# A change to a kernel

A Trainium2 kernel in Tile. Each change is traced through the code before it is run; then its result is given, and at the end why.

## The inputs

From the reference program:

~~~python
D_MODEL = 1024
BATCH = 1
SEQ = 1024
DEPTH = 1
DEC_BATCH = 1
DEC_SEQ = 1024
PAST_LEN = 128
HEAD_DIM = 64
N_HEADS = 8
N_KV = 2
GROUP = N_HEADS // N_KV
ATT_WIDTH = N_HEADS * HEAD_DIM
KV_WIDTH = N_KV * HEAD_DIM
GM_HEADS = 8
GM_HD = 64
GM_WIDTH = GM_HEADS * GM_HD
MIX_WIDTH = ATT_WIDTH + GM_WIDTH
IN_WIDTH = ATT_WIDTH + 2 * KV_WIDTH + 2 * GM_WIDTH
BLK = 128
WINDOW = 128
CHUNK = 128
N_BUCKETS = 32
MAX_DIST = 128
D_FF = int(math.ceil(8 * D_MODEL / 3 / 256) * 256)
EPS = 1e-6
NEG = -1e30
kernel_name = "hymba_style_window_gqa_gmlp_encoder"
_drawn_inputs = setup_inputs
def setup_inputs(seed: int = 0) -> dict:
    key = jax.random.key(seed)
    ks = jax.random.split(key, 20)
    f = jnp.float32
    nrm = lambda k, shape, s: jax.random.normal(k, shape, f) * s
    L = DEPTH
    return {
        "x_prompt": nrm(ks[0], (BATCH, SEQ, D_MODEL), 1.0),
        "x_sample": nrm(ks[1], (DEC_BATCH, DEC_SEQ, D_MODEL), 1.0),
        "rel_bias_table": nrm(ks[2], (N_BUCKETS, N_HEADS), 0.5),
        "norm1": 1.0 + nrm(ks[3], (L, D_MODEL), 0.05),
        "w_in": nrm(ks[4], (L, D_MODEL, IN_WIDTH), D_MODEL ** -0.5),
        "q_gain": 1.0 + nrm(ks[5], (L, HEAD_DIM), 0.05),
        "k_gain": 1.0 + nrm(ks[6], (L, HEAD_DIM), 0.05),
        "sink": nrm(ks[7], (L, N_HEADS), 0.5),
        "v_gain": 1.0 + nrm(ks[8], (L, GM_WIDTH), 0.05),
        "w_s": nrm(ks[9], (L, GM_HEADS, CHUNK, CHUNK), CHUNK ** -0.5),
        "b_s": 1.0 + nrm(ks[10], (L, GM_HEADS, CHUNK), 0.1),
        "attn_out_gain": 1.0 + nrm(ks[11], (L, ATT_WIDTH), 0.05),
        "gmlp_out_gain": 1.0 + nrm(ks[12], (L, GM_WIDTH), 0.05),
        "w_o": nrm(ks[13], (L, MIX_WIDTH, D_MODEL), MIX_WIDTH ** -0.5),
        "norm2": 1.0 + nrm(ks[14], (L, D_MODEL), 0.05),
        "w_gate": nrm(ks[15], (L, D_MODEL, D_FF), D_MODEL ** -0.5),
        "w_up": nrm(ks[16], (L, D_MODEL, D_FF), D_MODEL ** -0.5),
        "w_down": nrm(ks[17], (L, D_FF, D_MODEL), D_FF ** -0.5),
    }
def setup_inputs(seed=0):
    import zlib
    import numpy as np
    out = dict(_drawn_inputs(seed))
    spreads = {}
    factors = {'sink': 64.0, 'v_gain': 3.129, 'b_s': 3.565}
    for name, (base, spread) in spreads.items():
        noise = np.random.default_rng([zlib.crc32(name.encode()), seed]).standard_normal(out[name].shape)
        drawn = base * np.exp(spread * noise) if base else spread * noise
        out[name] = __import__('jax').numpy.asarray(drawn.astype(out[name].dtype))
    for name, factor in factors.items():
        out[name] = (out[name] * factor).astype(out[name].dtype)
    return out
~~~

## The kernel

This version passes the check below. Parts that the changes do not touch are left out, as marked.

~~~python
import math
from contextlib import ExitStack
import concourse.bass as bass
import concourse.tile as tile
from concourse import mybir
from concourse.masks import make_identity
from concourse._compat import with_exitstack
F32 = mybir.dt.float32
F32R = mybir.dt.float32r
F16 = mybir.dt.float16
AF = mybir.ActivationFunctionType
ALU = mybir.AluOpType
AX = mybir.AxisListType
P = 128
D = 1024
KD = D // P
NT = 16
TS = 8
NH = 8
NKV = 2
HD = 64
AW = 512
GW = 512
NF = 22
EPS = 1e-6
NEG = -1e30
SINK_CLAMP = 80.0
SQRT_2_PI = math.sqrt(2.0 / math.pi)
GROUP = 4
NFILL = 3
PT_L = (0, 3)
PG = 1
MIX_UP = 256.0
WO2_AT = (7, 10, 11, 13)
WO_LD = (5, 7, 10, 11)
WO_AT = (6, 8, 11, 12)
WO_NORM = 16384.0
H_NORM = 256.0
W_NORM = 16384.0
QK_UP = 4.0
QK_SC = QK_UP * QK_UP * math.sqrt(HD)
A_NORM = 16384.0
AT = dict(
    loadx=-43.881, xhi=-33.043, xlo=-30.276, rsum=-29.644, rpow=-29.313, proj=-23.505, pstep=0.544, evac=0.058, qksum=-15.892,
    scale=-12.631, turnq=-12.312, hi=-10.517, lo=-7.619, sc=0.192, tr=3.624, trd=4.116, pv=2.327, ex=2.811,
    norm=6.71, norm2=11.259, finish=17.507, finish_pow=17.97, finish2=40.676, gmf=-26.818, gmstep=2.858, ld_gv=-5.686, st1=1.728,
    ld_gu=21.124, sp_gv=-2.88, sp_gu=25.516, gvstep=0.02, gustep=0.288, st2=11.369,
)
DT = dict(
    ms0=-8.0, ms1=-7.5, mx0=-13.949, mx1=-11.679, xr0=-11.199, xr1=-7.545, ta=-5.743, tb=-3.638, tc=1.886, nu=8.268, nt=8.797, h0=10.459,
    p0=13, h1=14.83, p1=15.401, raw0=45.957, raw1=54.748, prep=52.704, preps=0.249, tl=57.369, tls=0.412, tk=58.051,
    tks=0.597, ul=64.811, uls=0.974, uk=67.481, uks=0.956,
)
TW = {
# ... lines 55 to 79 left out
):
    nc = tc.nc
    cp = ctx.enter_context(tc.tile_pool(name="cp", bufs=1))
    sm = ctx.enter_context(tc.tile_pool(name="sm", bufs=4))
    big = ctx.enter_context(tc.tile_pool(name="big", bufs=4))
    k4p = ctx.enter_context(tc.tile_pool(name="k4p", bufs=1))
    psm = ctx.enter_context(tc.tile_pool(name="psm", bufs=4, space=bass.MemoryType.PSUM))
    psx = ctx.enter_context(tc.tile_pool(name="psx", bufs=4, space=bass.MemoryType.PSUM))
    dr = ctx.enter_context(tc.tile_pool(name="dr", bufs=1, space=bass.MemoryType.DRAM))
    slots = {"L": 12, "M": 8, "XL": 3, "XN": 3, "S": 9}
    def k4(tag, name, shape=(P, D), dt=F32):
        return k4p.tile(list(shape), dt, tag=tag, name=name, bufs=slots[tag])
    def h16(name, shape=(P, KD, 512), dt=F32R):
        return big.tile(list(shape), dt, tag="h16", name=name)
    def backwards(ap):
        parts, (step, n) = ap.ap
        return bass.AP(tensor=ap.tensor, offset=ap.offset + (n - 1) * step, ap=[list(parts), [-step, n]])
    def small(name, w, bufs=2, dt=F32):
        return sm.tile([P, w], dt, tag=f"s_{name}", name=name, bufs=bufs)
    def mm(name, shape):
        return psm.tile(list(shape), F32, tag="mm", name=name)
    def xx(name, shape):
        return psx.tile(list(shape), F32, tag="xx", name=name)
    def split(hi, lo, src):
        nc.scalar.copy(hi, src)
        nc.vector.tensor_sub(lo, src, hi.bitcast(F32))
    def split16(hi, lo, src):
        nc.scalar.copy(hi, src)
        nc.vector.tensor_sub(lo, src, hi)
    def split_gain(hi, lo, src, gain):
        nc.scalar.mul(hi, src, gain)
        nc.vector.scalar_tensor_tensor(lo, src, gain, hi.bitcast(F32), ALU.mult, ALU.subtract)
    def split_gain16(hi, lo, src, gain):
        nc.scalar.mul(hi, src, gain)
        nc.vector.scalar_tensor_tensor(lo, src, gain, hi, ALU.mult, ALU.subtract)
    load = nc.sync.dma_start
    store = nc.sync.dma_start
    ident = cp.tile([P, P], F32, name="ident")
    make_identity(nc, ident)
    nhalf = cp.tile([P, 16], F32, name="nhalf")
    nc.gpsimd.memset(nhalf, -0.5)
    pm = cp.tile([P, 2], F32, name="pm")
    nc.gpsimd.memset(pm[:, 0:1], -0.5)
    nc.gpsimd.memset(pm[:, 1:2], 0.5)
    onec = cp.tile([P, P], F32, name="onec")
    nc.gpsimd.memset(onec, 1.0)
    cst = cp.tile([P, 3 * KD + 2 * NH + 2], F32, name="cst")
    nc.sync.dma_start(cst, consts)
    g1s, gos, n2g = (cst[:, n * KD : (n + 1) * KD] for n in range(3))
    sks, bss = (cst[:, 3 * KD + n * NH : 3 * KD + (n + 1) * NH] for n in range(2))
    qks = cst[:, 3 * KD + 2 * NH : 3 * KD + 2 * NH + 2]
    n2s = cp.tile([P, KD], F32, name="n2s")
    qkc = cp.tile([P, 16], F32, name="qkc")
# ... lines 133 to 136 left out
    nc.tensor.matmul(ps_qk, onec, qk2, start=True, stop=True)
# ... lines 138 to 149 left out
    skc = cp.tile([P, NH], F32, name="skc")
    nc.vector.tensor_scalar(skc, sks, -1.0, SINK_CLAMP, ALU.mult, ALU.add)
    def rsqrt_mean(name, ms, w, eps, up=1.0):
        t = small(name + "_e", w)
        if up == 1.0:
            nc.vector.tensor_scalar_add(t, ms, eps)
        else:
            nc.vector.tensor_scalar(t, ms, eps, up**-2, ALU.add, ALU.mult)
        r = small(name + "_r", w)
        nc.gpsimd.tensor_tensor(r, t, nhalf[:, :w], ALU.pow)
        return r
    mix_a = [dr.tile([P, AW], F32, name=f"mix_a{t}") for t in range(NT)]
    mix_g = [dr.tile([P, GW], F32, name=f"mix_g{t}") for t in range(NT)]
    x1_d = [dr.tile([P, D], F32, name=f"x1_d{t}") for t in range(NT)]
    t_d = [[dr.tile([P, 4, 512], F32, name=f"t_d{s}_{i}") for i in range(7)] for s in range(2)]
    act_d = [dr.tile([P, NF // 2, 2, 512], F32, name=f"act_d{i}") for i in range(7)]
    row_d = dr.tile([NH, 512], F32, name="row_d")
    rstd_all = cp.tile([P, NT], F32, name="rstd_all")
    rstd1 = [rstd_all[:, t : t + 1] for t in range(NT)]
    w_in_v = w_in.rearrange("(k p) c -> p k c", p=P)
# ... lines 170 to 172 left out
    hT = {}
    xst = {}
    def load_x(t):
        st = k4("XL", f"xs{t}", (P, KD, P))
        load(st, xT[t])
        xst[t] = st
    def split_x_hi(t):
        hi = k4("S", f"xh{t}", (P, KD, P), F32R)
        nc.scalar.copy(hi, xst[t])
        xst[t] = (xst[t], hi)
    def split_x_lo(t, eng=nc.vector):
        st, hi = xst.pop(t)
        lo = k4("S", f"xl{t}", (P, KD, P), F32R)
        eng.tensor_sub(lo, st, hi.bitcast(F32))
        hT[t] = lambda k: (hi[:, k, :], lo[:, k, :])
    def split_x(t):
        load_x(t)
        split_x_hi(t)
        split_x_lo(t)
    xms = {}
    xns = {}
    def rstd1_load(t, tag="XN"):
        xns[t] = k4(tag, f"xn{t}")
        load(xns[t], xn[t])
    def rstd1_sum(t):
        if t not in xns:
            rstd1_load(t)
        xt = xns.pop(t)
        xms[t] = small("x_ms", 1)
        nc.scalar.activation(xt, xt, AF.Square, scale=1.0 / 32.0, accum_out=xms[t])
    def rstd1_pow(t):
        e = small("x_e", 1)
        nc.vector.tensor_scalar_add(e, xms.pop(t), EPS)
        nc.gpsimd.tensor_tensor(rstd1[t], e, nhalf[:, :1], ALU.pow)
    def mm3(ps, x, w_hi, w_lo, first, last):
        xh, xl = x
        nc.tensor.matmul(ps, xh, w_hi, start=first, stop=False)
        nc.tensor.matmul(ps, xh, w_lo, start=False, stop=False)
        nc.tensor.matmul(ps, xl, w_hi, start=False, stop=last)
    def load_wq(k):
        st = k4("XN", f"wq{k}", (P, AW))
        load(st, w_in_v[:, k, 0:AW])
        split_gain(wq_hi[:, k, :], wq_lo[:, k, :], st, g1s[:, k : k + 1])
    def load_wkv(k0):
        st = k4("XN", f"wkv{k0}", (P, 4, 256))
        load(st, w_in_v[:, k0 : k0 + 4, AW : AW + 256])
        for j in range(4):
            k = k0 + j
            split_gain(wkv[:, 0, k, :], wkv[:, 1, k, :], st[:, j, :], g1s[:, k : k + 1])
    tabs = cp.tile([NKV * 16 + 1, NH], F32, name="tabs")
# ... lines 223 to 225 left out
    for k in range(KD):
# ... lines 227 to 242 left out
        if k == 2:
            ps_row = xx("ps_row", [NH, 512])
            nc.tensor.matmul(ps_row, tabs, oh, start=True, stop=True)
            rows = k4("S", "rows", (NH, 512))
            nc.vector.tensor_scalar_mul(rows, ps_row, bias_sc[0:NH])
            nc.gpsimd.dma_start(row_d, rows)
    for t in range(GROUP):
        hT[t] = lambda k, t=t: (his[k // 2][:, k % 2, t, :], los[k // 2][:, k % 2, t, :])
    for k0 in (0, 4):
        load_wkv(k0)
    for t in range(GROUP):
        rstd1_load(t, "L")
    bias = h16("bias", (P, NH, 384), F32)
    load(bias, bass.AP(tensor=row_d.tensor, offset=row_d.offset + 1, ap=[[1, P], [512, NH], [1, 384]]))
    junk = k4("S", "junk", (P, KD, P))
    vss = cp.tile([P, 2], F32, name="vss")
    nc.gpsimd.memset(vss, 0.0)
    nc.scalar.activation(junk, wkv[:, 0, :, P:256].bitcast(F32), AF.Square, accum_out=vss[:, 0:1])
    ps_v = xx("ps_v", [P, 2])
    nc.tensor.matmul(ps_v, onec, vss, start=True, stop=True)
    vtot = cp.tile([P, 1], F32, name="vtot")
    nc.vector.tensor_scalar_add(vtot, ps_v[:, 0:1], 1e-37)
    sv = cp.tile([P, 1], F32, name="sv")
    epsv = cp.tile([P, 1], F32, name="epsv")
    nc.gpsimd.tensor_tensor(sv, vtot, nhalf[:, :1], ALU.pow)
    nc.vector.tensor_scalar_mul(sv, sv, 512.0)
    nc.vector.tensor_scalar_min(epsv, sv, 1e18)
    nc.vector.tensor_mul(epsv, epsv, epsv)
    nc.vector.tensor_scalar_mul(epsv, epsv, EPS * MIX_UP**-2)
    kT = {}
    vS = {}
    def seq_tiles(s):
        kT[s] = k4("L", f"k{s}", (P, 2, TS * P), F16)
        vS[s] = k4("L", f"v{s}", (P, TS, 2, P), F16)
    qT = {}
    live = {}
    def proj_pieces(t):
        if t < GROUP:
            pq = pq0[t]
        else:
            pq = mm(f"pq{t}", [P, AW])
            for k in range(KD):
                mm3(pq, hT[t](k), wq_hi[:, k, :], wq_lo[:, k, :], k == 0, k == KD - 1)
                yield
        r1 = rstd1[t]
        qk = k4("S", f"qk{t}")
        nc.scalar.mul(
            qk[:, 0:AW].rearrange("p (j v d) -> p v j d", v=NKV, d=HD),
            pq.rearrange("p (v j d) -> p v j d", v=NKV, d=HD),
            r1,
        )
        pkv = (xx if t < GROUP else mm)(f"pkv{t}", [P, 256])
        live[t] = [qk, pkv]
        rs = small("rs", 1)
        nc.vector.tensor_mul(rs, r1, sv)
        live[t].append(rs)
        for k in range(KD):
            mm3(pkv, hT[t](k), wkv[:, 0, k, :], wkv[:, 1, k, :], k == 0, k == KD - 1)
            if k % 2:
                yield
    def proj_evac(t):
        s, i = divmod(t, TS)
        qk, pkv, rs = live[t]
        nc.scalar.mul(
            qk[:, AW : AW + P], pkv[:, 0:P], rstd1[t]
        )
        nc.scalar.mul(vS[s][:, i, 0, :], pkv[:, P:256], rs)
        sq = k4("XN", f"sq{t}")
        live[t].append(sq)
        nc.scalar.activation(sq[:, 0:640], qk[:, 0:640], AF.Square)
    def qk_sum(t):
        s, i = divmod(t, TS)
        qk, pkv, rs, sq = live[t]
        nc.vector.scalar_tensor_tensor(
            vS[s][:, i, 1, :], pkv[:, P:256], rs, vS[s][:, i, 0, :], ALU.mult, ALU.subtract
        )
        ss = small("qk_ss", 10)
        nc.vector.tensor_reduce(ss, sq[:, 0:640].rearrange("p (h d) -> p h d", d=HD), AX.X, ALU.add)
        live[t] = (qk, rsqrt_mean("qk", ss, 10, EPS * HD, 8.0))
    def qk_scale(t):
        qk, rqk = live[t]
        qd = qk[:, 0:640].rearrange("p (h d) -> p h d", d=HD)
        nc.vector.tensor_tensor(qd, qd, rqk[:, :, None].to_broadcast([P, 10, HD]), ALU.mult)
    def qk_turn(t):
        qk = live[t][0]
        pk = mm(f"pk{t}", [P, P])
        nc.tensor.transpose(pk, qk[:, AW:640], ident)
        pt = mm(f"pt{t}", [P, NH // 2, P])
        for j in range(NH // 2):
            nc.tensor.transpose(pt[:, j, :], qk[:, j * P : (j + 1) * P], ident)
        live[t] = (pk, pt)
    def qk_hi(t):
        s, i = divmod(t, TS)
        pk, pt = live[t]
        nc.scalar.mul(kT[s][:, 0, i * P : (i + 1) * P], pk, kgn)
        qT[t] = k4("S", f"qt{t}", (P, 2, NH // 2, P), F16)
        nc.scalar.mul(qT[t][:, 0], pt, qgn)
    def qk_lo(t):
        s, i = divmod(t, TS)
        pk, pt = live.pop(t)
        ks = slice(i * P, (i + 1) * P)
        nc.vector.scalar_tensor_tensor(
            kT[s][:, 1, ks], pk, kgn, kT[s][:, 0, ks], ALU.mult, ALU.subtract
        )
        nc.vector.scalar_tensor_tensor(
            qT[t][:, 1], pt, qgn, qT[t][:, 0], ALU.mult, ALU.subtract
        )
    ra_all = cp.tile([P, NT], F32, name="ra_all")
    class Attn:
        def __init__(self, t):
            self.t = t
            self.s, self.i = divmod(t, TS)
            self.lo_b, hi_b = max(self.i - 1, 0), min(self.i + 1, TS - 1)
            self.nb = hi_b - self.lo_b + 1
            self.W = self.nb * P
            self.off = (self.lo_b - self.i + 1) * P
            self.mn = small("mx", NH)
            self.sums = small("sums", NH)
            self.prs, self.pTs, self.phs = {}, {}, {}
# ... lines 362 to 384 left out
        def exps(self, hp):
            W = self.W
            sc = self.prs[hp]
            for v in range(NKV):
# ... lines 389 to 396 left out
                )
        def norm(self):
            self.e = e = small("ab", NH)
            nc.vector.tensor_tensor(e, self.mn, skc, ALU.min)
            nc.vector.tensor_add(e, e, sks)
            nc.scalar.activation(e, e, AF.Exp)
        def norm2(self):
            self.f = small("f", NH)
            nc.vector.tensor_add(self.e, self.sums, self.e)
            nc.vector.reciprocal(self.f, self.e)
        def turn(self, hp):
            W = self.W
            sc = self.prs.pop(hp)
            ph = k4("M", f"ph{self.t}_{hp}", (P, 2, 2, W), F16)
            nc.scalar.copy(ph[:, 0], sc[:, :, :W])
            nc.vector.tensor_sub(ph[:, 1], sc[:, :, :W], ph[:, 0])
            self.phs[hp] = ph
        def turn_dma(self, hp):
            ph, W = self.phs.pop(hp), self.W
            pT = k4("L" if hp in PT_L else "M", f"pT{self.t}_{hp}", (P, 2, 2, W), F16)
            dst = pT.rearrange("p c j (b q) -> p (c j b) q", q=P)
            load(dst, ph.rearrange("p c j w -> p (c j w)"), transpose=True)
            for v in range(NKV):
                self.pTs[v * GROUP + hp] = pT[:, :, v]
        def pv(self, h):
            if h == 0:
                self.po = mm(f"po{self.t}", [P, NH, HD])
            pT = self.pTs.pop(h)
            v = h // 4
            for b in range(self.nb):
                vh = vS[self.s][:, self.lo_b + b, 0, v * HD : (v + 1) * HD]
                vl = vS[self.s][:, self.lo_b + b, 1, v * HD : (v + 1) * HD]
                bs = slice(b * P, (b + 1) * P)
                nc.tensor.matmul(self.po[:, h, :], pT[:, 0, bs], vh, start=b == 0, stop=False)
                nc.tensor.matmul(self.po[:, h, :], pT[:, 0, bs], vl, start=False, stop=False)
                nc.tensor.matmul(self.po[:, h, :], pT[:, 1, bs], vh, start=False, stop=b == self.nb - 1)
        def finish(self):
            self.o = o = k4("L", f"o{self.t}", (P, 2, AW))
            nc.vector.tensor_tensor(
                o[:, 0].rearrange("p (h d) -> p h d", h=NH),
                self.po,
                self.f[:, :, None].to_broadcast([P, NH, HD]),
                ALU.mult,
            )
            self.ms = small("a_ms", 1)
            nc.scalar.activation(o[:, 1], o[:, 0], AF.Square, scale=1.0 / math.sqrt(AW), accum_out=self.ms)
        def finish_pow(self):
            t = small("a_e", 1)
            nc.vector.scalar_tensor_tensor(t, self.ms, MIX_UP**-2, epsv, ALU.mult, ALU.add)
            nc.gpsimd.tensor_tensor(ra_all[:, self.t : self.t + 1], t, nhalf[:, :1], ALU.pow)
        def finish2(self):
            store(mix_a[self.t], self.o[:, 0])
    wgl = {}
    gst = {}
    def load_gw(nm_, j):
        c0 = {"gv": 1280, "gu": 768}[nm_]
        gst[nm_, j] = k4("XL", f"st{nm_}{j}", (P, 2, 512))
        load(gst[nm_, j], w_in_v[:, 2 * j : 2 * j + 2, c0 : c0 + 512])
    def split_gw(nm_, k):
        if k == 0:
            wgl[nm_] = (h16(f"w{nm_}_hi"), h16(f"w{nm_}_lo"))
        hi, lo = wgl[nm_]
        split_gain(hi[:, k, :], lo[:, k, :], gst[nm_, k // 2][:, k % 2, :], g1s[:, k : k + 1])
    pxg = {}
    def gm_pieces(t, z):
        nm_ = ("gv", "gu")[z]
        if z == 0:
            pxg[t] = k4("S", f"xg{t}", (P, 2, GW))
        ps = mm(f"p{nm_}{t}", [P, GW])
        for k in range(KD):
            mm3(ps, hT[t](k), wgl[nm_][0][:, k, :], wgl[nm_][1][:, k, :], k == 0, k == KD - 1)
            yield
        if z:
            c = t % GROUP
            dst = grp[t // GROUP][0][c // 2][:, c % 2, :] if c else pxg[t][:, 1]
            nc.scalar.activation(dst, ps, AF.Gelu_apprx_tanh, scale=rstd1[t])
        elif t < NFILL:
            nc.scalar.mul(pxg[t][:, 0], ps, rstd1[t])
        else:
            nc.scalar.activation(pxg[t][:, 0], ps, AF.Gelu_apprx_tanh, scale=rstd1[t])
        yield
    def run(it, n=None):
        while n is None or n > 0:
            if next(it, "end") == "end":
                return False
            if n is not None:
                n -= 1
        return True
    seq_tiles(0)
    for t in range(GROUP):
# ... lines 487 to 489 left out
    def at(time, fn, *args):
        events.append((time, len(events), fn, args))
    att = {}
    fills = {}
    def start_attn(t):
        att[t] = Attn(t)
    def fill(t, n):
        if t not in fills:
            fills[t] = proj_pieces(t) if t < NT else gm_pieces(t - NT, 0)
        run(fills[t], n)
    def xlo(t):
        split_x_lo(t % NT)
    for t in range(NT):
        T = 8.0 * t
        R, Q, A = (T + TW.get((c, t), 0.0) for c in "RQA")
        if t < GROUP:
            at(-20.0 + t, lambda t: run(proj_pieces(t)), t)
            at(-16.0 + t + AT["st1"], proj_evac, t)
            at(-16.0 + t + AT["st1"], qk_sum, t)
        if t < GROUP - 1:
            at(-14.5 + t + AT["st2"], qk_scale, t)
            at(-14.0 + t + AT["st2"], qk_turn, t)
            at(-13.9 + t + AT["st2"], qk_hi, t)
            at(-13.5 + t + AT["st2"], qk_lo, t)
        if t == TS - 4:
            at(T, seq_tiles, 1)
        if t == NT - 3:
            for nm_ in ("gv", "gu"):
                for k in range(KD):
                    if k % 2 == 0:
                        at(T + AT["ld_" + nm_] + k * AT[nm_ + "step"], load_gw, nm_, k // 2)
                    at(T + AT["sp_" + nm_] + k * AT[nm_ + "step"], split_gw, nm_, k)
        if t >= GROUP:
            at(R + AT["loadx"], load_x, t)
            at(R + AT["xhi"], split_x_hi, t)
            at(R + AT["xlo"], xlo, t)
            at(R + AT["rsum"], rstd1_sum, t)
            at(R + AT["rpow"], rstd1_pow, t)
            for k in range(0, 13, PG):
                at(R + AT["proj"] + k * AT["pstep"], fill, t, PG)
            at(R + AT["proj"] + 12 * AT["pstep"] + AT["evac"], proj_evac, t)
            at(Q + AT["qksum"], qk_sum, t)
        if t >= GROUP - 1:
            at(Q + AT["scale"], qk_scale, t)
            at(Q + AT["turnq"], qk_turn, t)
            at(Q + AT["hi"], qk_hi, t)
            at(Q + AT["lo"], qk_lo, t)
        at(A - 0.01, start_attn, t)
        for h in range(NH):
            if h % 2:
                at(A + 7.5 + h + AT["pv"], lambda t, h: [att[t].pv(v * GROUP + h // 2) for v in range(NKV)], t, h)
                at(A + h - 0.5 + AT["sc"], lambda t, h: att[t].scores(h // 2), t, h)
                at(A + h + AT["ex"], lambda t, h: att[t].exps(h // 2), t, h)
                at(A + h + AT["tr"], lambda t, h: att[t].turn(h // 2), t, h)
                at(A + h + AT["trd"], lambda t, h: att[t].turn_dma(h // 2), t, h)
        for nm_ in ("norm", "norm2", "finish", "finish_pow", "finish2"):
            at(A + AT[nm_], lambda t, nm_: getattr(att[t], nm_)(), t, nm_)
    for t in range(NT, NT + NFILL):
        T = 8.0 * t
        at(T + AT["xhi"], load_x, t - NT)
        at(T + AT["xhi"], split_x_hi, t - NT)
        at(T + AT["xlo"], xlo, t)
        for k in range(9):
            at(T + AT["gmf"] + k * AT["gmstep"], fill, t, 1)
    events.sort(key=lambda e: e[:2])
    E = mybir.EngineType
    with tc.manual_schedule(engines={E.Pool}):
        for _, _, fn, args in events:
            fn(*args)
    ws_hi = k4("L", "ws_hi", (P, NH, P), F32R)
    ws_lo = k4("L", "ws_lo", (P, NH, P), F32R)
    st = k4("XL", "ws_st", (P, NH, P))
    load(st, wsT)
    split(ws_hi, ws_lo, st)
    vgs = k4("XN", "vgs", (P, GW))
# ... lines 565 to 575 left out
        xg = pxg.pop(t)
# ... lines 577 to 588 left out
    def gm_group(gi):
        run(gm_group_pieces(gi))
    def gm_group_pieces(gi):
        us, vh, vl = grp[gi]
        for h in range(NH):
# ... lines 594 to 599 left out
            for c2 in range(2):
                u2 = us[c2][:, :, h * HD : (h + 1) * HD]
                nc.vector.scalar_tensor_tensor(
                    u2, ps[:, c2 * 2 : c2 * 2 + 2, :], bss[:, h : h + 1], u2, ALU.add, ALU.mult
                )
            yield
        for c in range(GROUP):
            t = gi * GROUP + c
            g = us[c // 2][:, c % 2, :]
            jk = k4("S", f"gj{t}", (P, GW))
            ms = small("x_ms", 1)
            nc.scalar.activation(jk, g, AF.Square, scale=1.0 / math.sqrt(GW), accum_out=ms)
            rg = rsqrt_mean("v", ms, 1, EPS, MIX_UP)
            nc.vector.tensor_scalar_mul(jk, g, rg)
            store(mix_g[t], jk)
    wo = {}
    wss = cp.tile([P, KD], F32, name="wss")
    wgain = cp.tile([P, KD], F32, name="wgain")
    winv = cp.tile([P, 1], F32, name="winv")
    def wo_sum(k):
        st = k4("XN", f"wss{k}")
        load(st, w_o[k * P : (k + 1) * P, :])
        nc.scalar.activation(st, st, AF.Square, scale=gos[:, k : k + 1], accum_out=wss[:, k : k + 1])
    def wo_gain():
        ps = xx("ps_w", [P, KD])
        nc.tensor.matmul(ps, onec, wss, start=True, stop=True)
        tot = small("m", 1)
        nc.vector.tensor_reduce(tot, ps, AX.X, ALU.add)
        nc.vector.tensor_scalar_add(tot, tot, 1e-37)
        r = small("den", 1)
        nc.gpsimd.tensor_tensor(r, tot, nhalf[:, :1], ALU.pow)
        nc.gpsimd.tensor_tensor(winv, tot, pm[:, 1:2], ALU.pow)
        nc.vector.tensor_scalar_mul(winv, winv, 1.0 / (WO_NORM * MIX_UP))
        nc.vector.tensor_scalar_mul(r, r, WO_NORM)
# ... lines 634 to 637 left out
    def wo_load(k):
        wraw[k] = [k4("XN", f"wr{j}", (P, 2, 512)) for j in (k, k + 4)]
        for r, j in zip(wraw[k], (k, k + 4)):
            load(r, w_o[j * P : (j + 1) * P, :].rearrange("p (z d) -> p z d", z=2))
    def wo_step(k):
        r0, r1 = wraw[k]
        for r, j in ((r0, k), (r1, k + 4)):
            tc.keep_in_program_order(nc.scalar.mul(r, r, wgain[:, j : j + 1]))
        b11, b12, b21, b22 = r0[:, 0], r0[:, 1], r1[:, 0], r1[:, 1]
        split16(wo[0][0][:, k, :], wo[0][1][:, k, :], b11)
        split16(wo[2][0][:, k, :], wo[2][1][:, k, :], b21)
        nc.vector.tensor_sub(b11, b12, b11)
        nc.vector.tensor_sub(b12, b22, b12)
        nc.vector.tensor_sub(b22, b22, b11)
        nc.vector.tensor_sub(b21, b21, b22)
    def wo_step2(k):
        r0, r1 = wraw.pop(k)
        b11, b12, b21, b22 = r0[:, 0], r0[:, 1], r1[:, 0], r1[:, 1]
        for i, src in ((1, b22), (3, b12), (4, b11), (5, b21)):
            split16(wo[i][0][:, k, :], wo[i][1][:, k, :], src)
    def wo_last():
        wo[6] = [k4("L", f"wo6{c}", (P, 4, 512), F16) for c in "hl"]
        for z in range(2):
            st = k4("XN", f"wq_{z}", (P, 2, 512))
            r0 = (4 + 2 * z) * P
            load(st, w_o[r0 : r0 + 2 * P, 512:D].rearrange("(k p) d -> p k d", p=P))
            for j in range(2):
                k = 2 * z + j
                split_gain16(wo[6][0][:, k, :], wo[6][1][:, k, :], st[:, j], wgain[:, 4 + k : 5 + k])
    h2 = {}
    st_b = {}
    EARLY = [(0, 0), (0, 1), (1, 0), (1, 1)]
    kss = cp.tile([P, 8], F32, name="kss")
    winvs, wsc = {}, {}
    def early_sum(i):
        p, m = EARLY[i // 2]
        st = k4("XL", f"es{i}")
        load(st, (wg, wu)[m][2 * p + i % 2].rearrange("p k c -> p (k c)"))
        nc.scalar.activation(st, st, AF.Square, accum_out=kss[:, i : i + 1])
    def early_scale():
        ps = xx("ps_es", [P, 4, 2])
        nc.tensor.matmul(ps, onec, kss, start=True, stop=True)
        er = cp.tile([P, 2, 4], F32, name="es_er")
        e, r = er[:, 0], er[:, 1]
        nc.vector.tensor_reduce(e, ps, AX.X, ALU.add)
        nc.vector.tensor_scalar(e, e, W_NORM**-2, 1e-37, ALU.mult, ALU.add)
        nc.gpsimd.tensor_tensor(r, e, nhalf[:, 0:4], ALU.pow)
        nc.vector.tensor_mul(e, e, r)
        nc.vector.tensor_scalar_mul(e, e, n2r[:, 1:2])
        for j, key in enumerate(EARLY):
            wsc[key], winvs[key] = r[:, j : j + 1], e[:, j : j + 1]
    pairs = [(s * TS + q, s * TS + q + 4) for s in range(2) for q in range(4)]
    mixes, xrs, pms = {}, {}, {}
    def mix_load(t):
        mixes[t] = k4("XL", f"mix{t}")
        load(mixes[t][:, 0:AW], mix_a[t])
        load(mixes[t][:, AW:D], mix_g[t])
    def mix_scale(t):
        nc.scalar.mul(mixes[t][:, 0:AW], mixes[t][:, 0:AW], ra_all[:, t : t + 1])
    def xr_load(t):
        xrs[t] = k4("XN", f"xr{t}")
        load(xrs[t], xn[t])
# ... lines 700 to 722 left out
    def turn_b(n):
        sc, ops, done = st_b[n]
        a11, a12, p21, a22 = pms.pop(n)
        a21, s1, s2, s3, s4 = (sc[:, i] for i in range(5))
        nc.vector.tensor_sub(s3, a11, a21)
        nc.vector.tensor_sub(s2, s1, a11)
        split16(*ops[1], s2)
        nc.vector.tensor_sub(s4, a12, s2)
        split16(*ops[3], s3)
        done.extend((1, 3))
    def turn_c(n):
        sc, ops, done = st_b[n]
        assert 1 in done
        split16(*ops[4], sc[:, 1])
        split16(*ops[6], sc[:, 4])
        done.extend((4, 6))
# ... lines 739 to 774 left out
            wo_step(WO_AT.index(t))
        if t in WO2_AT:
            wo_step2(WO2_AT.index(t))
        if t in WO_LD:
            wo_load(WO_LD.index(t))
    def norm_pair(name, total, mul, width=1):
        e = cp.tile([P, 2 * width], F32, name=name + "_e")
        r = cp.tile([P, 2 * width], F32, name=name + "_r")
        for j in range(2):
            nc.vector.tensor_scalar(e[:, j : j + 1], total, mul, 1e-37, ALU.mult, ALU.add)
        nc.gpsimd.tensor_tensor(r, e, pm, ALU.pow)
        return r
    n2ss = small("m", 1)
    n2j = small("sums", KD)
    nc.scalar.activation(n2j, n2g, AF.Square, accum_out=n2ss)
    ps_n2 = xx("ps_n2", [P, 1])
    nc.tensor.matmul(ps_n2, onec, n2ss, start=True, stop=True)
    n2r = norm_pair("n2", ps_n2, H_NORM**-2)
    nc.vector.tensor_scalar_mul(n2s, n2g, n2r[:, 0:1])
    early_scale()
    def o_product(ops, i, ps, first, last):
        for k in range(4):
            mh, ml = ops[i][0][:, k, :], ops[i][1][:, k, :]
            wh, wl = wo[i][0][:, k, :], wo[i][1][:, k, :]
            more = dict(skip_group_check=not first)
            nc.tensor.matmul(ps, mh, wh, start=first and k == 0, stop=False, **more)
            nc.tensor.matmul(ps, mh, wl, start=False, stop=False, **more)
            nc.tensor.matmul(ps, ml, wh, start=False, stop=last and k == 3, **more)
    def o_norm(t):
        xt = x1s.pop(t)
        store(x1_d[t], xt)
        xs = k4("L", f"xs{t}")
        ms = small("a_ms", 1)
        nc.scalar.activation(xs, xt, AF.Square, scale=1.0 / 32.0, accum_out=ms)
        r2 = rsqrt_mean("a", ms, 1, EPS)
        nc.scalar.mul(xs, xt, r2)
        st_b["x", t] = xs
    def o_pair(n):
        def product(i, ps, first, last):
            tick(7 * n + i)
            assert i in st_b[n][2]
            o_product(st_b[n][1], i, ps, first, last)
# ... lines 817 to 820 left out
        def done(x, z, src):
            sl = slice(z * 512, (z + 1) * 512)
            nc.vector.scalar_tensor_tensor(x[:, sl], src, winv, x[:, sl], ALU.mult, ALU.add)
# ... lines 824 to 851 left out
    def o_h2(t):
        xs = st_b.pop(("x", t))
        hf = k4("L", f"hf{t}", (P, KD, P))
        for z in range(2):
            pt = xx(f"ph{t}_{z}", [P, 4, P])
            for j in range(4):
                k = z * 4 + j
                nc.tensor.transpose(pt[:, j, :], xs[:, k * P : (k + 1) * P], ident)
            for j in range(4):
                k = z * 4 + j
                nc.scalar.mul(hf[:, k, :], pt[:, j, :], n2s[:, k : k + 1])
        h2s[t] = hf
# ... lines 864 to 869 left out
        def put(op, src):
            if s == 0 and op < 4:
                if op % 2 == 0 and (s, op) not in tops:
                    top_pair(s, op)
                hi, lo = tops[s, op]
                split16(hi[:, :, cs], lo[:, :, cs], src)
            else:
                store(t_d[s][op][:, :, cs], src)
# ... lines 878 to 895 left out
    traw = {}
    def top_load(s, i, z, tag="XL"):
        traw[s, i, z] = k4(tag, f"tr{s}_{i}_{z}", (P, 2, 512))
        assert s == 0 or len(puts) == NT
        load(traw[s, i, z], t_d[s][i][:, 2 * z : 2 * z + 2, :])
    def top_pair(s, i):
        pair = h16(f"top{s}_{i}", (P, 2, 2, 4, 512), F16)
        for j in range(2):
            tops[s, i + j] = (pair[:, j, 0], pair[:, j, 1])
# ... lines 905 to 911 left out
        hi, lo = tops[s, i]
        convs.append((s, i, z))
        raw = traw.pop((s, i, z))
# ... lines 915 to 920 left out
    NP = NF // 2
    visits = [(0, (0,))] + [(p, (0, 1)) for p in range(1, NP)] + [(0, (1,))]
    mats = [(v, m, s) for v, (p, ss) in enumerate(visits) for s in ss for m in range(2)]
    def load_raw(key, tag=None):
        v, m = key
        p = visits[v][0]
        w = (wg, wu)[m]
        raws[key] = []
        for c in range(2):
            r = k4(tag or ("XL", "XN")[m], f"raw{v}_{m}_{c}", (P, KD, P))
            load(r, w[2 * p + c])
            raws[key].append(r)
    junk_e = []
    def square_sum(src, acc):
        if not junk_e:
            junk_e.append(k4("XN", "junk_e"))
        nc.scalar.activation(junk_e[0], src, AF.Square, accum_out=acc)
    def key_sum(key):
        ss = small("mx", 2)
        for c in range(2):
            square_sum(raws[key][c].rearrange("p k c -> p (k c)"), ss[:, c : c + 1])
        wsc[key] = ss
# ... lines 943 to 945 left out
        ps = xx(f"pks{p}_{m}", [P, 2])
        nc.tensor.matmul(ps, onec, ss, start=True, stop=True)
        tot = small("m", 1)
# ... lines 949 to 984 left out
    def product(key, s, i, ps, first, last):
        op = wops[key, i]
        th, tl = tops[s, i]
        assert s == 0 and i < 4 or (s, i, 1) in convs
        for k in range(4):
            more = dict(skip_group_check=not first)
            nc.tensor.matmul(ps, op[:, 0, k, :], th[:, k, :], start=first and k == 0, stop=False, **more)
            nc.tensor.matmul(ps, op[:, 0, k, :], tl[:, k, :], start=False, stop=False, **more)
            nc.tensor.matmul(ps, op[:, 1, k, :], th[:, k, :], start=False, stop=last and k == 3, **more)
    gates = {}
    last = {}
    def last_step(i):
        for fn in last.get(i, ()):
            fn()
    asum = [cp.tile([P, 2 * NP], F32, name=f"asum{s}") for s in range(2)]
    wdss = cp.tile([P, NF], F32, name="wdss")
    def wd_sum(c):
        st = k4("XL", f"wds{c}")
        load(st, wd[c * P : (c + 1) * P, :])
        nc.scalar.activation(st, st, AF.Square, accum_out=wdss[:, c : c + 1])
    wd_next = iter(range(NF))
    def wd_step():
        c = next(wd_next, None)
        if c is not None:
            wd_sum(c)
    def soon(key, i):
        if i == 0:
            load_raw(key, "XN")
        for j in {2: (0, 1), 3: (2, 3), 4: (4,), 5: (5,), 6: (6,)}.get(i, ()):
            prep_op(key, j)
    def matrix(n):
# ... lines 1016 to 1029 left out
        def prep(i):
# ... lines 1031 to 1069 left out
            if m == 1 and final:
                prep_op(nxt, i)
                if i == 5:
                    key_scale((v + 1, 1))
        def gate(dst, src):
            nc.scalar.activation(dst, src, AF.Silu, scale=iv)
        def up(g, src):
            nc.vector.scalar_tensor_tensor(g, src, iv, g, ALU.mult, ALU.mult)
        def mul(i, ps, first, last):
            if n < 6:
                tick(56 + 7 * n + i)
            product(key, s, i, ps, first, last)
# ... lines 1082 to 1128 left out
    def do(time, fn, *args):
        side.append((time, len(side), fn, args))
    def tick(time):
        while side and side[0][0] <= time:
            _, _, fn, args = side.pop(0)
            fn(*args)
    for n, pair in enumerate(pairs):
        T = 7 * n
# ... lines 1137 to 1155 left out
    for k in range(14):
        do(DT["ul"] + k * DT["uls"], top_load, 1, k // 2, k % 2)
        do(DT["uk"] + k * DT["uks"], top_conv, 1, k // 2, k % 2)
    side.sort(key=lambda e: e[:2])
    for n in range(len(pairs)):
        o_pair(n)
    tick(56)
    def all_sum(name, cols, mul):
        w = cols.shape[1]
        ps = xx(f"ps{name}", [P, w])
        nc.tensor.matmul(ps, onec, cols, start=True, stop=True)
        tot = cp.tile([P, 1], F32, name=name + "_t")
        nc.vector.tensor_reduce(tot, ps, AX.X, ALU.add)
        return norm_pair(name, tot, mul)
    wds = []
    blocks = [p for p, ss in visits if 1 in ss]
    def load_wd(p):
        if p < 4:
            if p % 2 == 0:
                wds.append(h16(f"wd{p}", (P, 2, 2, 2, 512), F32))
                wds.append(wds[-1])
            blk = wds[p][:, p % 2]
# ... lines 1178 to 1180 left out
        for j in range(2):
            c = 2 * blocks[p] + j
            load(parts[j], wd[c * P : (c + 1) * P, :].rearrange("p (z d) -> p z d", z=2))
        wblk[p] = parts
    wblk = {}
    asc, dinv = {}, {}
    wdr = []
    def act_scale(s):
        asc[s] = all_sum(f"asr{s}", asum[s], A_NORM**-2)
        dinv[s] = cp.tile([P, 1], F32, name=f"dinv{s}")
        nc.vector.tensor_mul(dinv[s], asc[s][:, 1:2], wdr[0][:, 1:2])
    def down_prep(i, p, late=None):
        st = k4("XN" if late is not None and p % 2 else "XL", f"as{i}_{p}", (P, 2, 512))
        load(st, act_d[i][:, blocks[p]])
        if i == 0:
            load_wd(p)
        x1, x2 = wblk[p][0][:, 0], wblk[p][0][:, 1]
        x3, x4 = wblk[p][1][:, 0], wblk[p][1][:, 1]
        a = k4("S", f"a{i}_{p}", (P, 2, 2, 512), F16)
        w = {0: x1, 2: x3, 3: x2, 5: x3, 4: x1, 6: x4}.get(i)
        if i == 1:
            wt = k4("M", f"wt{p}", (P, 512))
            w = wt
            nc.vector.tensor_sub(x1, x2, x1)
            nc.vector.tensor_sub(w, x4, x1)
            nc.vector.tensor_sub(x3, x3, w)
        elif i == 3:
            nc.vector.tensor_sub(w, x4, x2)
        wop = k4("M", f"wop{i}_{p}", (P, 2, 512), F16)
        split_gain16(wop[:, 0], wop[:, 1], w, wdr[0][:, 0:1])
        def split_act(s):
            split_gain16(a[:, 0, s], a[:, 1, s], st[:, s], asc[s][:, 0:1])
        if late is None:
            split_act(0)
            split_act(1)
        else:
            split_act(0)
            late.append(lambda: split_act(1))
        return a, wop
# ... lines 1220 to 1232 left out
    LEAD = 5
# ... lines 1234 to 1242 left out
    def rows_of(b, i):
        h, z = corner[i]
        s, q = divmod(b, 4)
        return s * TS + h * 4 + q, slice(z * 512, (z + 1) * 512)
    def y_load(i):
        if i in (2, 6):
            yb = h16(f"yb{i}", (P, 8, 512), F32)
            ys = [yb[:, b] for b in range(8)]
        else:
            pairs = [k4("XN" if c < 3 else "S", f"y{i}_{c}", (P, 2, 512)) for c in range(4)]
            ys = [pairs[b // 2][:, b % 2] for b in range(8)]
        for b in range(8):
            t, sl = rows_of(b, i)
            load(ys[b], x1_d[t][:, sl])
        return ys
# ... lines 1258 to 1307 left out
_OUT_SHAPE = (NT, P, D)
# ... lines 1309 to 1324 left out
def _layout(inputs):
# ... lines 1326 to 1328 left out
    xT = x.reshape(NT, P, KD, P).transpose(0, 3, 2, 1)
    def cols(w):
        return w[0].reshape(KD, P, NF, P).transpose(2, 1, 0, 3)
    def per_part(v):
        return v.reshape(-1, P).T
# ... lines 1334 to 1353 left out
def kernel(**inputs):
# ... lines 1355 to 1360 left out
    for name, a in _layout(inputs):
        arrays[f"in_{name}_dram"] = a
        args.append(
            nc.dram_tensor(f"in_{name}_dram", a.shape, _mybir.dt.from_np(a.dtype), kind="ExternalInput").ap()
        )
    args.append(nc.dram_tensor("out_0_dram", _OUT_SHAPE, F32, kind="ExternalOutput").ap())
# ... lines 1367 to 1372 left out
~~~

## The check

Each version is built for the chip and then run in the instruction-level simulator with its race detector on. The run must end, and the outputs must be finite and agree with the reference within bounds. A version can fail by a data race, a semaphore race, a deadlock, NaN or inf, wrong values, a read of memory that it has not written, or a refusal by the build. The simulator fills memory that was never written with NaN and refuses most reads of bytes that still belong to an earlier tile. Tile gives a tile its slot at its first write; tiles of one tag take their slots in the order in which the code first writes them, while other ready work may be reordered; a deadlock over slots is found when the kernel is built. The race detector takes semaphore waits and drains, with what follows from them, as order. Queue order serves between TensorE's matmuls and transposes, except in the row-tile case below; on another engine it does not order a compute instruction's write after an earlier compute instruction's read, whatever the distance. It also counts as data races, when nothing orders them, two engines on one PSUM bank and 32-partition quadrant, reads included; two matmuls from different row tiles of one tiling mode into one bank and quadrant; and two Pool instructions in which different Q7 cores both read or both write the same 16 partitions, the cores being counted from each operand's start partition. A wait on an engine's compute instruction covers its earlier compute instructions. Most reads of SBUF or PSUM bytes last written under another tensor's name are refused, padding included.

## Change 1, to the kernel above

~~~diff
--- before.py
+++ after.py
@@ -40,11 +40,13 @@
 QK_UP = 4.0
 QK_SC = QK_UP * QK_UP * math.sqrt(HD)
 A_NORM = 16384.0
+X_NORM = 16384.0
+NCOL = 152
 AT = dict(
     loadx=-43.881, xhi=-33.043, xlo=-30.276, rsum=-29.644, rpow=-29.313, proj=-23.505, pstep=0.544, evac=0.058, qksum=-15.892,
     scale=-12.631, turnq=-12.312, hi=-10.517, lo=-7.619, sc=0.192, tr=3.624, trd=4.116, pv=2.327, ex=2.811,
-    norm=6.71, norm2=11.259, finish=17.507, finish_pow=17.97, finish2=40.676, gmf=-26.818, gmstep=2.858, ld_gv=-5.686, st1=1.728,
-    ld_gu=21.124, sp_gv=-2.88, sp_gu=25.516, gvstep=0.02, gustep=0.288, st2=11.369,
+    norm=6.71, norm2=11.259, finish=17.507, finish_pow=17.97, finish2=40.676, gmf=-24.0, xg=-10.5, ghi=-32.5, glo=-30.3, sm_gv=-4.5, sc_gv=-2.9, sm_gu=22.0, sc_gu=23.5, gmstep=2.858, ld_gv=-5.686, st1=1.728,
+    ld_gu=21.124, sp_gv=-1.8, sp_gu=25.0, gvstep=0.02, gustep=0.288, st2=11.369,
 )
 DT = dict(
     ms0=-8.0, ms1=-7.5, mx0=-13.949, mx1=-11.679, xr0=-11.199, xr1=-7.545, ta=-5.743, tb=-3.638, tc=1.886, nu=8.268, nt=8.797, h0=10.459,
@@ -114,6 +116,12 @@
         nc.vector.scalar_tensor_tensor(lo, src, gain, hi, ALU.mult, ALU.subtract)
     load = nc.sync.dma_start
     store = nc.sync.dma_start
+    cols = cp.tile([P, NCOL], F32, name="cols")
+    used = [0]
+    def col(n):
+        used[0] += n
+        assert used[0] <= NCOL
+        return cols[:, used[0] - n : used[0]]
     ident = cp.tile([P, P], F32, name="ident")
     make_identity(nc, ident)
     nhalf = cp.tile([P, 16], F32, name="nhalf")
@@ -185,11 +193,27 @@
         lo = k4("S", f"xl{t}", (P, KD, P), F32R)
         eng.tensor_sub(lo, st, hi.bitcast(F32))
         hT[t] = lambda k: (hi[:, k, :], lo[:, k, :])
+    xg = col(2 * NT).rearrange("p (a t) -> p a t", a=2)
+    def x_scale():
+        ps = xx("ps_x", [P, NT])
+        nc.tensor.matmul(ps, onec, ms_all, start=True, stop=True)
+        nc.vector.tensor_scalar(xg[:, 1], ps, D * X_NORM**-2, 1e-37, ALU.mult, ALU.add)
+        nc.gpsimd.tensor_tensor(xg[:, 0], xg[:, 1], nhalf[:, :NT], ALU.pow)
+        nc.vector.tensor_mul(xg[:, 1], xg[:, 1], xg[:, 0])
+    def split_g_hi(t):
+        st = xst[t]
+        x16 = k4("S", f"x16_{t}", (P, 2, KD, P), F16)
+        nc.scalar.mul(x16[:, 0], st, xg[:, 0, t : t + 1])
+        xst[t] = (st, x16)
+    def split_g_lo(t):
+        st, x16 = xst.pop(t)
+        nc.vector.scalar_tensor_tensor(x16[:, 1], st, xg[:, 0, t : t + 1], x16[:, 0], ALU.mult, ALU.subtract)
+        hT[t] = lambda k: (x16[:, 0, k, :], x16[:, 1, k, :])
     def split_x(t):
         load_x(t)
-        split_x_hi(t)
-        split_x_lo(t)
-    xms = {}
+        split_g_hi(t)
+        split_g_lo(t)
+    ms_all = col(NT)
     xns = {}
     def rstd1_load(t, tag="XN"):
         xns[t] = k4(tag, f"xn{t}")
@@ -198,11 +222,10 @@
         if t not in xns:
             rstd1_load(t)
         xt = xns.pop(t)
-        xms[t] = small("x_ms", 1)
-        nc.scalar.activation(xt, xt, AF.Square, scale=1.0 / 32.0, accum_out=xms[t])
+        nc.scalar.activation(xt, xt, AF.Square, scale=1.0 / 32.0, accum_out=ms_all[:, t : t + 1])
     def rstd1_pow(t):
         e = small("x_e", 1)
-        nc.vector.tensor_scalar_add(e, xms.pop(t), EPS)
+        nc.vector.tensor_scalar_add(e, ms_all[:, t : t + 1], EPS)
         nc.gpsimd.tensor_tensor(rstd1[t], e, nhalf[:, :1], ALU.pow)
     def mm3(ps, x, w_hi, w_lo, first, last):
         xh, xl = x
@@ -255,15 +278,15 @@
     bias = h16("bias", (P, NH, 384), F32)
     load(bias, bass.AP(tensor=row_d.tensor, offset=row_d.offset + 1, ap=[[1, P], [512, NH], [1, 384]]))
     junk = k4("S", "junk", (P, KD, P))
-    vss = cp.tile([P, 2], F32, name="vss")
+    vss = col(2)
     nc.gpsimd.memset(vss, 0.0)
     nc.scalar.activation(junk, wkv[:, 0, :, P:256].bitcast(F32), AF.Square, accum_out=vss[:, 0:1])
     ps_v = xx("ps_v", [P, 2])
     nc.tensor.matmul(ps_v, onec, vss, start=True, stop=True)
-    vtot = cp.tile([P, 1], F32, name="vtot")
+    vtot = col(1)
     nc.vector.tensor_scalar_add(vtot, ps_v[:, 0:1], 1e-37)
-    sv = cp.tile([P, 1], F32, name="sv")
-    epsv = cp.tile([P, 1], F32, name="epsv")
+    sv = col(1)
+    epsv = col(1)
     nc.gpsimd.tensor_tensor(sv, vtot, nhalf[:, :1], ALU.pow)
     nc.vector.tensor_scalar_mul(sv, sv, 512.0)
     nc.vector.tensor_scalar_min(epsv, sv, 1e18)
@@ -446,17 +469,39 @@
             nc.gpsimd.tensor_tensor(ra_all[:, self.t : self.t + 1], t, nhalf[:, :1], ALU.pow)
         def finish2(self):
             store(mix_a[self.t], self.o[:, 0])
-    wgl = {}
-    gst = {}
+    wgl, graw, gsc = {}, {}, {}
+    gss = col(2 * KD)
+    asum = [cp.tile([P, NF], F32, name=f"asum{s}") for s in range(2)]
+    r1g = {nm_: asum[z][:, 0:NT] for z, nm_ in enumerate(("gv", "gu"))}
     def load_gw(nm_, j):
         c0 = {"gv": 1280, "gu": 768}[nm_]
-        gst[nm_, j] = k4("XL", f"st{nm_}{j}", (P, 2, 512))
-        load(gst[nm_, j], w_in_v[:, 2 * j : 2 * j + 2, c0 : c0 + 512])
+        if j == 0:
+            graw[nm_] = h16(f"raw{nm_}", (P, KD, 512), F32)
+        load(graw[nm_][:, 2 * j : 2 * j + 2], w_in_v[:, 2 * j : 2 * j + 2, c0 : c0 + 512])
+    def sum_gw(nm_, j):
+        c = KD * (nm_ == "gu") + 2 * j
+        for k in (2 * j, 2 * j + 1):
+            jk = k4("XL", f"jg{nm_}{k}", (P, 512))
+            nc.scalar.activation(
+                jk, graw[nm_][:, k], AF.Square, scale=g1s[:, k : k + 1], accum_out=gss[:, c + k % 2 : c + k % 2 + 1]
+            )
+    def scale_gw(nm_):
+        c = KD * (nm_ == "gu")
+        ps = xx(f"ps_{nm_}", [P, KD])
+        nc.tensor.matmul(ps, onec, gss[:, c : c + KD], start=True, stop=True)
+        q = col(6 + KD)
+        nc.vector.tensor_reduce(q[:, 0:1], ps, AX.X, ALU.add)
+        for n in range(2):
+            nc.vector.tensor_scalar(q[:, 2 + n : 3 + n], q[:, 0:1], W_NORM**-2, 1e-37, ALU.mult, ALU.add)
+        nc.gpsimd.tensor_tensor(q[:, 4:6], q[:, 2:4], pm, ALU.pow)
+        nc.vector.tensor_scalar_mul(q[:, 6:], g1s, q[:, 4:5])
+        gsc[nm_] = q
+        nc.vector.scalar_tensor_tensor(r1g[nm_], rstd_all, q[:, 5:6], xg[:, 1], ALU.mult, ALU.mult)
     def split_gw(nm_, k):
         if k == 0:
-            wgl[nm_] = (h16(f"w{nm_}_hi"), h16(f"w{nm_}_lo"))
-        hi, lo = wgl[nm_]
-        split_gain(hi[:, k, :], lo[:, k, :], gst[nm_, k // 2][:, k % 2, :], g1s[:, k : k + 1])
+            wgl[nm_] = h16(f"w{nm_}16", (P, KD, 2, 512), F16)
+        w = wgl[nm_][:, k]
+        split_gain16(w[:, 0], w[:, 1], graw[nm_][:, k], gsc[nm_][:, 6 + k : 7 + k])
     pxg = {}
     def gm_pieces(t, z):
         nm_ = ("gv", "gu")[z]
@@ -464,16 +509,16 @@
             pxg[t] = k4("S", f"xg{t}", (P, 2, GW))
         ps = mm(f"p{nm_}{t}", [P, GW])
         for k in range(KD):
-            mm3(ps, hT[t](k), wgl[nm_][0][:, k, :], wgl[nm_][1][:, k, :], k == 0, k == KD - 1)
+            mm3(ps, hT[t](k), wgl[nm_][:, k, 0], wgl[nm_][:, k, 1], k == 0, k == KD - 1)
             yield
         if z:
             c = t % GROUP
             dst = grp[t // GROUP][0][c // 2][:, c % 2, :] if c else pxg[t][:, 1]
-            nc.scalar.activation(dst, ps, AF.Gelu_apprx_tanh, scale=rstd1[t])
+            nc.scalar.activation(dst, ps, AF.Gelu_apprx_tanh, scale=r1g[nm_][:, t : t + 1])
         elif t < NFILL:
-            nc.scalar.mul(pxg[t][:, 0], ps, rstd1[t])
+            nc.scalar.mul(pxg[t][:, 0], ps, r1g[nm_][:, t : t + 1])
         else:
-            nc.scalar.activation(pxg[t][:, 0], ps, AF.Gelu_apprx_tanh, scale=rstd1[t])
+            nc.scalar.activation(pxg[t][:, 0], ps, AF.Gelu_apprx_tanh, scale=r1g[nm_][:, t : t + 1])
         yield
     def run(it, n=None):
         while n is None or n > 0:
@@ -497,8 +542,6 @@
         if t not in fills:
             fills[t] = proj_pieces(t) if t < NT else gm_pieces(t - NT, 0)
         run(fills[t], n)
-    def xlo(t):
-        split_x_lo(t % NT)
     for t in range(NT):
         T = 8.0 * t
         R, Q, A = (T + TW.get((c, t), 0.0) for c in "RQA")
@@ -518,11 +561,14 @@
                 for k in range(KD):
                     if k % 2 == 0:
                         at(T + AT["ld_" + nm_] + k * AT[nm_ + "step"], load_gw, nm_, k // 2)
+                        at(T + AT["sm_" + nm_] + k * AT[nm_ + "step"], sum_gw, nm_, k // 2)
                     at(T + AT["sp_" + nm_] + k * AT[nm_ + "step"], split_gw, nm_, k)
+                at(T + AT["sc_" + nm_], scale_gw, nm_)
+            at(T + AT["xg"], x_scale)
         if t >= GROUP:
             at(R + AT["loadx"], load_x, t)
             at(R + AT["xhi"], split_x_hi, t)
-            at(R + AT["xlo"], xlo, t)
+            at(R + AT["xlo"], split_x_lo, t)
             at(R + AT["rsum"], rstd1_sum, t)
             at(R + AT["rpow"], rstd1_pow, t)
             for k in range(0, 13, PG):
@@ -547,8 +593,8 @@
     for t in range(NT, NT + NFILL):
         T = 8.0 * t
         at(T + AT["xhi"], load_x, t - NT)
-        at(T + AT["xhi"], split_x_hi, t - NT)
-        at(T + AT["xlo"], xlo, t)
+        at(T + AT["ghi"], split_g_hi, t - NT)
+        at(T + AT["glo"], split_g_lo, t - NT)
         for k in range(9):
             at(T + AT["gmf"] + k * AT["gmstep"], fill, t, 1)
     events.sort(key=lambda e: e[:2])
@@ -613,9 +659,9 @@
             nc.vector.tensor_scalar_mul(jk, g, rg)
             store(mix_g[t], jk)
     wo = {}
-    wss = cp.tile([P, KD], F32, name="wss")
-    wgain = cp.tile([P, KD], F32, name="wgain")
-    winv = cp.tile([P, 1], F32, name="winv")
+    wss = col(KD)
+    wgain = col(KD)
+    winv = col(1)
     def wo_sum(k):
         st = k4("XN", f"wss{k}")
         load(st, w_o[k * P : (k + 1) * P, :])
@@ -667,7 +713,7 @@
     h2 = {}
     st_b = {}
     EARLY = [(0, 0), (0, 1), (1, 0), (1, 1)]
-    kss = cp.tile([P, 8], F32, name="kss")
+    kss = col(8)
     winvs, wsc = {}, {}
     def early_sum(i):
         p, m = EARLY[i // 2]
@@ -778,8 +824,8 @@
         if t in WO_LD:
             wo_load(WO_LD.index(t))
     def norm_pair(name, total, mul, width=1):
-        e = cp.tile([P, 2 * width], F32, name=name + "_e")
-        r = cp.tile([P, 2 * width], F32, name=name + "_r")
+        e = col(2 * width)
+        r = col(2 * width)
         for j in range(2):
             nc.vector.tensor_scalar(e[:, j : j + 1], total, mul, 1e-37, ALU.mult, ALU.add)
         nc.gpsimd.tensor_tensor(r, e, pm, ALU.pow)
@@ -996,7 +1042,6 @@
     def last_step(i):
         for fn in last.get(i, ()):
             fn()
-    asum = [cp.tile([P, 2 * NP], F32, name=f"asum{s}") for s in range(2)]
     wdss = cp.tile([P, NF], F32, name="wdss")
     def wd_sum(c):
         st = k4("XL", f"wds{c}")
@@ -1164,7 +1209,7 @@
         w = cols.shape[1]
         ps = xx(f"ps{name}", [P, w])
         nc.tensor.matmul(ps, onec, cols, start=True, stop=True)
-        tot = cp.tile([P, 1], F32, name=name + "_t")
+        tot = col(1)
         nc.vector.tensor_reduce(tot, ps, AX.X, ALU.add)
         return norm_pair(name, tot, mul)
     wds = []
@@ -1187,7 +1232,7 @@
     wdr = []
     def act_scale(s):
         asc[s] = all_sum(f"asr{s}", asum[s], A_NORM**-2)
-        dinv[s] = cp.tile([P, 1], F32, name=f"dinv{s}")
+        dinv[s] = col(1)
         nc.vector.tensor_mul(dinv[s], asc[s][:, 1:2], wdr[0][:, 1:2])
     def down_prep(i, p, late=None):
         st = k4("XN" if late is not None and p % 2 else "XL", f"as{i}_{p}", (P, 2, 512))
~~~

### Trace

1. Hunks in order.
 - Constants: X_NORM, NCOL=152, and new AT times (gmf=-24.0, xg=-10.5, ghi=-32.5, glo=-30.3, sm_/sc_ times, sp_gv=-1.8, sp_gu=25.0).
 - `cols`, a [P,152] F32 tile in pool cp, is handed out by `col(n)`.
 - `xg`, `x_scale`, `split_g_hi`, `split_g_lo`: fp16 x operands in tag S, one PSUM tile in tag xx.
 - `ms_all` replaces the `xms` small tiles.
 - vss, vtot, sv, epsv, wss, wgain, winv, kss, the norm_pair tiles, tot and dinv move into `cols`.
 - `graw` in tag h16, junk `jg` in tag XL, `gss` of 16 columns, `scale_gw`, and fp16 `wgl` in tag h16.
 - `asum` is created earlier as [P,22]; its first 16 columns serve as `r1g`.
 - gm_pieces takes fp16 operands and the `r1g` scale.
 - The event list gains sum_gw, scale_gw, x_scale and split_g events.

2. Does `cols` overflow its 152 columns? xg 32, ms_all 16, vss 2 and vtot, sv, epsv 3 give 53. gss 16 gives 69. Two calls of `q = col(6 + KD)` give 97. wss, wgain, winv add 17 for 114, and kss makes 122. The n2 norm_pair adds 4 for 126. Two act_scale calls add 2×(1+4)+2 = 12, for 138. A wdr sum through all_sum would add 5, for 143. Any further callers could only be in left-out lines, so no overflow is shown.

3. Are the new fp16 operands the right size and dtype? `x16` is (P,2,8,128) F16: 2×8×128×2 = 4096 bytes, the same as a [P,1024] F32 tile of tag S. `wg..16` is (P,8,2,512) F16: 16384 bytes, the same as an h16 tile of 8×512×4. `raw..` is also 16384 bytes. In mm3 both operands are F16 for the gm products, and both F32R for the q/k/v products. t=0..2 take split_g through the events and later tiles through `split_x`. Closed.

4. Is `x_scale` legal? The matmul takes onec [P,128] and ms_all [P,16] to a [P,16] output in PSUM. VectorE reads PSUM and writes SBUF; Pool reads only `xg[:, 1]` and nhalf, both SBUF. The Trainium skill page on PSUM forbids GpSimd access to PSUM, and none occurs. Closed.

5. Are all 16 columns of ms_all written before `x_scale`? It is emitted at 104-10.5 = 93.5. For t=15, rstd1_sum is at 120-29.644 = 90.356 plus TW("R",15). The TW table is left out, as are the lines that sum t=0..3. With a zero shift it is in time; the point stays open and carries no weight.

6. Does the name `xg` collide? `xg = pxg.pop(t)` sits at body depth in gm_chain, where it is a local. The closures of x_scale and split_g read the outer `xg`. `ms_all` is assigned before any call of x_scale. Closed.

7. Order of the gv events, with T=104 and gvstep 0.02.
 - load_gw: 98.314 to 98.434.
 - sum_gw: `T + AT["sm_gv"] + k * 0.02` for k=0,2,4,6, giving 99.5, 99.54, 99.58, 99.62.
 - scale_gw: 104-2.9 = 101.1.
 - split_gw: 102.2 to 102.34; the first gm fill is at 128-24 = 104.

 All eight columns gss[:,0:8] are written by the four sum calls before scale_gw is traced. Closed for gv.

8. Order of the gu events, with gustep 0.288.
 - load_gw j=0..3: 125.124, 125.700, 126.276, 126.852.
 - sum_gw: 104+22.0 = 126.0 for k=0; 126.576 for k=2; 127.152 for k=4; 104+22.0+6×0.288 = 127.728 for k=6.
 - scale_gw: 104+23.5 = 127.5.
 - split_gw: 129.0 onward.

 127.5 lies before 127.728. `events.sort(key=lambda e: e[:2])` orders by time first, so `scale_gw("gu")` is called before `sum_gw("gu", 3)`. No TW entry enters these times.

9. Which bytes does that leave unwritten? In sum_gw with nm_="gu", j=3: c = 8+6 = 14, so k=6 writes gss column 14 and k=7 writes column 15. In scale_gw c=8, and `nc.tensor.matmul(ps, onec, gss[:, c : c + KD], ...)` reads columns 8 to 15. Columns 8 to 13 come from j=0,1,2. Could another line fill 14 and 15? `gss = col(2 * KD)` hands out a slice with no memset; the only memset of a col slice is `nc.gpsimd.memset(vss, 0.0)`, on two other columns. `used` only grows, so no other slice covers these bytes. `cols` has a bufs=1 pool tile to itself.

10. Could the scheduler repair the order? Dependencies follow traced program order. The later accum_out into columns 14 and 15 is a write after the matmul's read, so it is held behind the matmul. The matmul depends only on the writers traced before it. Tile sees `cols` as already written in other columns, and those two columns still hold the simulator's never-written fill.

11. What follows from it? The fill is NaN. The ones matmul puts NaN into ps columns 6 and 7; the tensor_reduce makes q[:,0] NaN, then q[:,4:6], every gain in q[:,6:], the whole fp16 gu weight and r1g["gu"]. The NaN would reach the output only if this read and the later reads of NaN were let through.

12. Remaining places. `asum` has 22 columns, equal to 2×NP with NP=11; r1g uses 0:16 and the later owner writes under the same tile name. The wait for the h16 slot of rawgv at 98.3 falls before the last q products of t=15 near 100.3. Only Pool is on the manual schedule there, and those products need no XL tile first written after rawgv, so no cycle shows in the printed lines.

13. Weighing. The fault of steps 8 to 10 rests on printed constants and is certain on every schedule: a matmul reads two columns of gss that nothing has written. The point of step 5 is only possible. The forecast is a read of never-written memory, with NaN as its visible consequence and the nearest alternative label.

Verdict before the run: it reads memory that it has not written, or goes out of bounds (chance of passing: 3 in 100).

### Result

The version read memory that it had not written, or went out of bounds.

~~~text
RuntimeError: Attempt to read data for sbuf tensor cols_75 (id: 6) accessed memory that's partially uninitialized
~~~

## Trying a fix

Steps 8 and 9 found this fault: `cols_75` is the tile `cols`, and columns 14 and 15 of its slice `gss` are the likely bytes; the message names no columns. `sc_gu` must put `scale_gw("gu")` after 127.728 and before 129.0. The `gv` times already hold.

~~~diff
--- before.py
+++ after.py
@@ -46,5 +46,5 @@
     loadx=-43.881, xhi=-33.043, xlo=-30.276, rsum=-29.644, rpow=-29.313, proj=-23.505, pstep=0.544, evac=0.058, qksum=-15.892,
     scale=-12.631, turnq=-12.312, hi=-10.517, lo=-7.619, sc=0.192, tr=3.624, trd=4.116, pv=2.327, ex=2.811,
-    norm=6.71, norm2=11.259, finish=17.507, finish_pow=17.97, finish2=40.676, gmf=-24.0, xg=-10.5, ghi=-32.5, glo=-30.3, sm_gv=-4.5, sc_gv=-2.9, sm_gu=22.0, sc_gu=23.5, gmstep=2.858, ld_gv=-5.686, st1=1.728,
+    norm=6.71, norm2=11.259, finish=17.507, finish_pow=17.97, finish2=40.676, gmf=-24.0, xg=-10.5, ghi=-32.5, glo=-30.3, sm_gv=-4.5, sc_gv=-2.9, sm_gu=22.0, sc_gu=24.2, gmstep=2.858, ld_gv=-5.686, st1=1.728,
     ld_gu=21.124, sp_gv=-1.8, sp_gu=25.0, gvstep=0.02, gustep=0.288, st2=11.369,
 )
~~~

With `sc_gu=24.2` the call of `scale_gw("gu")` falls at 128.2, after the last sum at 127.728 and before the first split at 129.0, so all eight columns are written when the matmul reads them. No tile or column is added; the first write of `ps_gu` moves later in the trace but keeps its place in the order of tag xx. The remaining risk is `x_scale` at 93.5, should a left-out `TW` entry delay the sum of tile 15 beyond it. Chance of passing: 85 in 100.

The patched version passed the check.

The run confirms the order at `sc_gu=24.2`; it does not test the numeric headroom on other inputs, and it was not on a chip. The patch cures the fault and gives up no part of the change. With that first write of `ps_gu` the whole `scale_gw("gu")` call moves, its Pool `pow` to `q[:, 4:6]` included. The risk named for `x_scale` did not appear. The printed lines show no other place to mend.

## Why change 1 failed

The deciding rule, refusal of never-written reads, comes from the check; the order comes from the code. Before the change no sum stood between load and split: `split_gw` took its gain from `g1s`, a slice of the loaded `cst`, so these times had no such order to keep.

The refusal is the simulator's; on a chip the matmul would be expected to use whatever those bytes held (not run). The code applies both the gain `q[:, 4:5]` and its inverse `q[:, 5:6]`, so moderate stale values could cancel. NaN or huge ones, or negative ones large enough to make the total negative, could spoil the root or the fp16 range, so the result depends on leftovers.

The trace in hindsight. The forecast was right, by the right cause. Steps 8, 9 and 10 decided it, and they hold. The column count to 143, the gv times and the NaN path in step 11 recount correctly, though that path was not run.

Steps 2, 5 and 12 touched left-out lines (possible further `col` callers, `TW` and the early sums, slot holders) and said so or used zero shifts. Steps 3 and 6 also rest on left-out lines, the calls of `split_x` and the head of the function around `xg = pxg.pop(t)`, and closed without saying so. The patched version settles that the 152 columns suffice, that `ms_all` is ready for `x_scale`, and that no slot deadlock arises. The trace named no second fault; step 5's possible one does not appear in the patched version's check.

To carry over. When producers and a consumer are placed by hand-written times with a per-step stride, compute the last producer's time, here start + 6 × step, and compare it with the consumer's; do this for each set of constants, since gv was in order and gu was not.
